# A change to a kernel

A Trainium2 kernel in raw Bass. Each change is traced through the code before it is run; then its result is given, and at the end why.

## The inputs

From the reference program:

~~~python
D_MODEL = 1024
BATCH = 1
SEQ = 2048
DEPTH = 1
DEC_BATCH = 8
DEC_SEQ = 4
PAST_LEN = 4096
PAGE_SIZE = 128
HEAD_DIM = 64
A_HEADS = 4
A_KV_HEADS = 2
A_WINDOW = 128
B_HEADS = 6
B_PATTERNS = ((128, 1), (512, 4), (2048, 16))
B_WINDOW_MAX = 2048
C_HEADS = 6
DECAY_LORA = 64
AAA_LORA = 64
GATE_LORA = 128
D_FF = 4 * D_MODEL
Q_BLOCK = 128
RMS_EPS = 1e-5
GN_EPS = 64e-5
A_Q = A_HEADS * HEAD_DIM
A_KV = A_KV_HEADS * HEAD_DIM
B_W = B_HEADS * HEAD_DIM
C_W = C_HEADS * HEAD_DIM
C_PROJ = 3 * C_W + DECAY_LORA + AAA_LORA + GATE_LORA
IN_COLS = A_Q + 2 * A_KV + 3 * B_W + C_PROJ
MIX_W = A_Q + B_W + C_W
IN_SPLITS = (A_Q, A_Q + A_KV, A_Q + 2 * A_KV, A_Q + 2 * A_KV + B_W,
             A_Q + 2 * A_KV + 2 * B_W, A_Q + 2 * A_KV + 3 * B_W)
C_SPLITS = (C_W, 2 * C_W, 3 * C_W, 3 * C_W + DECAY_LORA, 3 * C_W + DECAY_LORA + AAA_LORA)
kernel_name = 'hybrid_swa_sink_dilated_rwkv7_step'
~~~

The reference program's inputs, by name, type and shape:

~~~text
x_prompt: float32 [1, 2048, 1024]
x_sample: float32 [8, 4, 1024]
cache_a_k: float32 [1, 8, 128, 2, 64]
cache_a_v: float32 [1, 8, 128, 2, 64]
cache_b_k: float32 [1, 8, 2048, 6, 64]
cache_b_v: float32 [1, 8, 2048, 6, 64]
state_c_wkv: float32 [1, 8, 6, 64, 64]
state_c_shift: float32 [1, 8, 1408]
norm1_g: float32 [1, 1024]
norm2_g: float32 [1, 1024]
w_in: float32 [1, 1024, 3072]
w_out: float32 [1, 1024, 1024]
a_sink: float32 [1, 4]
c_mu: float32 [1, 1408]
c_w0: float32 [1, 384]
c_w2: float32 [1, 64, 384]
c_a0: float32 [1, 384]
c_a2: float32 [1, 64, 384]
c_g2: float32 [1, 128, 384]
c_k_k: float32 [1, 384]
c_k_a: float32 [1, 384]
c_r_k: float32 [1, 6, 64]
c_ln_w: float32 [1, 384]
c_ln_b: float32 [1, 384]
mlp_up: float32 [1, 1024, 4096]
mlp_down: float32 [1, 4096, 1024]
final_norm_g: float32 [1024]
~~~

## The kernel

This version passes the check below. Parts that the changes do not touch are left out, as marked.

~~~python
from collections import namedtuple
from contextlib import ExitStack
import numpy as np
import concourse.bass as bass
from concourse import mybir
F32 = mybir.dt.float32
F32R = mybir.dt.float32r
ACT = mybir.ActivationFunctionType
ALU = mybir.AluOpType
AX = mybir.AxisListType
P = 128
D = 1024
KC = D // P
SEQ, NB, NQ = 2048, 8, 4
NS = NB * NQ
T = SEQ + NS
# ... lines 17 to 19 left out
FMB = 20
# ... lines 21 to 23 left out
class Scope:
    def __init__(self, nc, ctx, outer):
        self.nc, self.ctx, self.outer = nc, ctx, outer
    def sb(self, name, shape, dt=F32):
        return self.ctx.enter_context(self.nc.sbuf_tensor(name, shape, dt))
    def ps(self, name, shape):
        return self.ctx.enter_context(self.nc.psum_tensor(name, shape, F32))
    def sem(self, name):
        handle = self.outer.enter_context(self.nc.semaphore(name))
        self.outer.held.append(handle)
        return handle
class Era(ExitStack):
    def __init__(self, nc):
        super().__init__()
        self.nc, self.held = nc, []
# ... lines 39 to 44 left out
def project(nc, outer, xT, g1, ones, w_fm, w_v, projT, vtok):
    with ExitStack() as ctx:
        s = Scope(nc, ctx, outer)
# ... lines 48 to 52 left out
        on = s.sb("p1_ones", [P, P])
        eps = s.sb("p1_eps", [P, 1])
        wr = [s.sb(f"p1_wr{i}", [P, KC, P]) for i in range(2)]
        wh = [s.sb(f"p1_wh{i}", [P, KC, P], F32R) for i in range(2)]
        wl = [s.sb(f"p1_wl{i}", [P, KC, P], F32R) for i in range(2)]
        ob = [s.sb(f"p1_ob{i}", [P, NV]) for i in range(NG)]
        vr = s.sb("p1_vr", [P, SEQ // P + 1])
        with ExitStack() as start:
            xs = [start.enter_context(nc.sbuf_tensor(f"p1_xs{i}", [P, KH, TG], F32)) for i in range(NX)]
# ... lines 62 to 72 left out
        w_in = [s.sem(f"p1_w_in{i}") for i in range(2)]
# ... lines 74 to 81 left out
        w_high = s.sem("p1_w_high")
        w_low = s.sem("p1_w_low")
# ... lines 84 to 90 left out
        NT = SEQ // P + 1
        tiles = [(P * i, P) for i in range(SEQ // P)] + [(SEQ, NS)]
        cols = lambda gi: slice(gi * TG, (gi + 1) * TG)
        raw = lambda gi, k: xs[(2 * gi + k // KH) % NX][:, k % KH, :]
# ... lines 95 to 97 left out
        block = ctx.enter_context(nc.Block())
        @block.sync
        def _(sp):
            def load_w(n):
                if n >= 2:
                    sp.wait_ge(w_low, n - 1)
                if n < FMB:
                    sp.dma_start(wr[n % 2][:, :, :], w_fm[n]).then_inc(w_in[n % 2], 16)
                else:
                    sp.dma_start(flat(wr[n % 2][:, :, :]), vpart(w_v, n - FMB)).then_inc(w_in[n % 2], 16)
            def load_x(gi):
                for h in (2 * gi, 2 * gi + 1):
                    if h >= NX:
                        sp.wait_ge(folded, h - NX + 1)
                    ks = slice(h % 2 * KH, h % 2 * KH + KH)
                    sp.dma_start(xs[h % NX][:, :, :], xT[:, ks, cols(gi)]).then_inc(x_in[h % NX], 16)
            def load_x0(i):
                n = KC // NP0
                ks = slice(i * n, (i + 1) * n)
                sp.dma_start(xs[i * n // KH][:, i * n % KH:i * n % KH + n, :], xT[:, ks, cols(0)]).then_inc(x0_in[i], 16)
# ... lines 118 to 136 left out
            with sp.Fori(1, FMB // 2 - 1) as i:
                for j in range(2):
                    for gi in range(NG):
                        sp.wait_ge(evac, (2 * i + j) * NG + gi + 1)
                        sp.dma_start(projT[2 * i + j, :, cols(gi)], ob[gi][:, 0:TG]).then_inc(stored[gi], 16)
                        if gi == 2:
                            sp.wait_ge(w_low, 2 * i + j + 1)
                            sp.dma_start(wr[j][:, :, :], w_fm[2 * i + j + 2]).then_inc(w_in[j], 16)
# ... lines 145 to 156 left out
        def passes(pe, out, wh_, wl_, mh, ml, k):
            pe.matmul(out, wh_, mh, start=(k == 0), stop=False)
            pe.matmul(out, wh_, ml, start=False, stop=False)
            return pe.matmul(out, wl_, mh, start=False, stop=(k == KC - 1))
        @block.tensor
        def _(pe):
# ... lines 163 to 168 left out
            def product(j, gi, b, fresh=False):
                for k in range(KC):
                    if fresh:
                        pe.wait_ge(h_low, gi * KC + k + 1)
                    mm = passes(pe, bank[b][:, 0:TG], wh[j][:, k, :], wl[j][:, k, :],
                                xh[:, k, cols(gi)], xl[:, k, cols(gi)], k)
                mm.then_inc(block_done, 1)
            for gi in range(NG):
                for b in range(2):
                    pe.wait_ge(w_low, b + 1)
# ... lines 179 to 186 left out
            for b in (2, 3):
                pe.wait_ge(w_low, b + 1)
# ... lines 189 to 198 left out
            with pe.Fori(2, FMB // 2) as i:
                for j in range(2):
                    pe.wait_ge(w_low, 2 * i + j + 1)
# ... lines 202 to 204 left out
            pe.wait_ge(w_low, FMB + VP)
# ... lines 206 to 213 left out
        def _(act):
            def high_x(gi, k):
# ... lines 216 to 221 left out
                act.activation(xh[:, k, cols(gi)], raw(gi, k), ACT.Copy, scale=g[:, k:k + 1]).then_inc(h_high, 1)
            def high_w(n):
                act.wait_ge(w_in[n % 2], 16 * (n // 2 + 1))
                if n >= 2:
                    act.wait_ge(block_done, 9 if n == 2 else (n - 1) * NG + 1)
                act.activation(wh[n % 2][:, :, :], wr[n % 2][:, :, :], ACT.Copy).then_inc(w_high, 1)
# ... lines 228 to 231 left out
            def root(gi):
                act.wait_ge(summed, gi + 1)
                act.activation(rs[:, cols(gi)], sbank[:, 0:TG], ACT.Sqrt, bias=eps[:, 0:1], scale=1.0 / D).then_inc(rooted, 1)
# ... lines 235 to 251 left out
            with act.Fori(2, FMB // 2) as i:
                for j in range(2):
                    act.wait_ge(w_in[j], 16 * (i + 1))
                    act.wait_ge(block_done, (2 * i + j - 1) * NG + 1)
                    act.activation(wh[j][:, :, :], wr[j][:, :, :], ACT.Copy).then_inc(w_high, 1)
            for i in range(VP):
                n = FMB + i
                act.wait_ge(w_in[n % 2], 16 * (n // 2 + 1))
                act.activation(vpart(wvh, i), flat(wr[n % 2][:, :, :]), ACT.Copy).then_inc(w_high, 1)
        @block.vector
        def _(dve):
            def low_x(gi, k):
                dve.wait_ge(h_high, gi * KC + k + 1)
                dve.scalar_tensor_tensor(out=xl[:, k, cols(gi)], in0=raw(gi, k), scalar=g[:, k:k + 1],
                                         in1=xh[:, k, cols(gi)].bitcast(F32), op0=ALU.mult, op1=ALU.subtract).then_inc(h_low, 1)
            def low_w(n, j):
                dve.wait_ge(w_high, n + 1)
                dve.tensor_tensor(wl[j][:, :, :], wr[j][:, :, :], wh[j][:, :, :].bitcast(F32),
                                  ALU.subtract).then_inc(w_low, 1)
# ... lines 271 to 278 left out
            def block_out(b):
                for gi in range(NG):
# ... lines 281 to 283 left out
                    if gi < VP and b + 1 == FMB:
                        v = FMB + gi
                        dve.wait_ge(w_high, v + 1)
                        dve.tensor_tensor(vpart(wvl, gi), flat(wr[v % 2][:, :, :]), vpart(wvh, gi).bitcast(F32),
                                          ALU.subtract).then_inc(w_low, 1)
# ... lines 289 to 314 left out
            with dve.Fori(2, FMB // 2 - 1) as i:
                for j in range(2):
                    for gi in range(NG):
# ... lines 318 to 320 left out
                        if gi == 0:
                            dve.wait_ge(w_high, 2 * i + j + 2)
                            dve.tensor_tensor(wl[1 - j][:, :, :], wr[1 - j][:, :, :], wh[1 - j][:, :, :].bitcast(F32),
                                              ALU.subtract).then_inc(w_low, 1)
# ... lines 325 to 342 left out
TQ = SEQ // P
# ... lines 344 to 351 left out
CK = SEQ // NCL
def prompt_attention(nc, outer, projT, vtok, mask_w, mask_0, sinks, ident, mixT):
# ... lines 354 to 371 left out
    with ExitStack() as ctx:
        s = Scope(nc, ctx, outer)
        qr = s.sb("p2_qr", [P, SEQ])
        q = [s.sb(f"p2_q{i}", [P, SEQ]) for i in range(2)]
        k = [s.sb(f"p2_k{i}", [P, SEQ]) for i in range(2)]
        kc = [s.sb(f"p2_kc{i}", [P, SEQ]) for i in range(2)]
# ... lines 378 to 430 left out
        block = ctx.enter_context(nc.Block())
        hp = lambda h: slice(HD * h, HD * (h + 1))
        cq = lambda g: slice(CQ * g, CQ * (g + 1))
        quarter = lambda c: slice(CK * c, CK * (c + 1))
# ... lines 435 to 444 left out
        def _(sp):
# ... lines 446 to 449 left out
            def load_k(u):
# ... lines 451 to 454 left out
                if u < A_PAIRS:
                    lo = CK if u == 0 else 0
                    for h in range(2):
                        sp.dma_start(k[u % 2][hp(h), lo:SEQ], projT[KB[u], hp(u), lo:SEQ]).then_inc(k_in[u % 2], 16)
                else:
                    sp.dma_start(k[u % 2][:, :], projT[KB[u], :, 0:SEQ]).then_inc(k_in[u % 2], 16)
            def load_v(u):
                if u >= 2:
                    wait_super(sp, NCL * (u - 1) - 1)
                if u < A_PAIRS:
                    sp.dma_start(v[u % 2][:, :, 0:HD],
                                 vtok[0:SEQ, hp(u)].rearrange("(t p) c -> p t c", p=P)).then_inc(v_in[u % 2], 16)
                else:
                    cols = slice(P * (u - A_PAIRS + 1), P * (u - A_PAIRS + 2))
                    sp.dma_start(v[u % 2][:, :, :],
                                 vtok[0:SEQ, cols].rearrange("(t p) c -> p t c", p=P)).then_inc(v_in[u % 2], 16)
# ... lines 471 to 473 left out
            def store(n):
                sp.wait_ge(o_copied, n + 1)
                sp.dma_start(mixT[n // NCL, :, quarter(n % NCL)], mo[n % NMO][:, :]).then_inc(m_stored[n % NMO], 16)
# ... lines 477 to 482 left out
            sp.dma_start(idt[:, :], ident).then_inc(consts_in, 16)
# ... lines 484 to 501 left out
        def _(pool):
            def sort(u, c):
# ... lines 504 to 506 left out
                part = slice(NCL * c, NCL * (c + 1))
                pool.tensor_copy(q[u % 2][:, :].rearrange("p (t g i) -> p t g i", g=NCL, i=CQ)[:, part],
                                 qr[:, :].rearrange("p (t i g) -> p t g i", g=NCL, i=CQ)[:, part]).then_inc(q_sorted, 1)
                if u >= A_PAIRS:
                    if c == 0:
                        pool.wait_ge(k_in[u % 2], k_value(u))
                    ks = slice(P * c, P * (c + 1))
                    pool.tensor_copy(kc[u % 2][:, :].rearrange("p (g s) -> p g s", g=NCL)[:, :, ks],
                                     k[u % 2][:, :].rearrange("p (s g) -> p g s", g=NCL)[:, :, ks]).then_inc(k_sorted, 1)
# ... lines 516 to 531 left out
        def _(pe):
# ... lines 533 to 590 left out
            def near_v(m):
# ... lines 592 to 598 left out
                for j in range(nn):
                    for h in range(2):
                        vh = slice(0, HD) if u < A_PAIRS else hp(h)
# ... lines 602 to 664 left out
        def _(act):
# ... lines 666 to 676 left out
            def copy_turn(m, i):
# ... lines 678 to 681 left out
                act.activation(into, out_of, ACT.Copy).then_inc(s_copied, 1)
            act.wait_ge(consts_in, 64)
            def copy_rec(sup):
# ... lines 685 to 687 left out
                act.activation(rsb[sup % 2][:, :, :, :], rbank[:, :, :, :], ACT.Copy).then_inc(r_copied, 1)
# ... lines 689 to 781 left out
    both = np.arange(2 * P)[None, :]
# ... lines 783 to 791 left out
def offset_count(dist, patterns):
    count = sum(((dist >= 0) & (dist <= win) & (dist % d == 0)).astype(np.float64) for win, d in patterns)
    return np.where(count > 0, np.log(np.maximum(count, 1)) / SCALE, -1e30)
# ... lines 795 to 803 left out
def sample_attention(nc, outer, projT, vtok, kbT, vb, kaT, va, mask_b, mask_a, sink_a, ident, mixT):
    RB, RA = 6 * NQ, 4 * NQ
    NBUF = 3
    with ExitStack() as ctx:
        s = Scope(nc, ctx, outer)
# ... lines 809 to 860 left out
        block = ctx.enter_context(nc.Block())
        half = lambda h: slice(HD * h, HD * h + HD)
        consts = ([(qa[half(u), h, :], projT[u, half(h), SEQ:T]) for u in range(2) for h in range(2)]
                  + [(qb[:, :, :], projT[3:6, :, SEQ:T].rearrange("u p t -> p u t")),
                     (kn[:, :, :], projT[6:9, :, SEQ:T].rearrange("u p t -> p u t")), (kna[:, :], projT[2, :, SEQ:T]),
                     (vn[:, :, :], vtok[SEQ:T, :].rearrange("(b q) c -> q b c", q=NQ)), (mb[:, :], mask_b),
                     (idt[:, :], ident)])
        consts_a = [(kca[:, :, :], kaT), (vca[:, :, :], va), (ma[:, :, :], mask_a), (ska[:, :, :], sink_a)]
        @block.sync
        def _(sp):
            for dst, src in consts:
                sp.dma_start(dst, src).then_inc(c_in, 16)
            for b in range(NB):
                if b == 2:
                    for dst, src in consts_a:
                        sp.dma_start(dst, src).then_inc(a_in, 16)
# ... lines 877 to 882 left out
            sp.dma_start(mixT[0:PAIRS, :, SEQ:T].rearrange("u p t -> p u t"), mo[:, :, :]).then_inc(stored, 16)
# ... lines 884 to 941 left out
        def _(act):
            for b in range(NB):
# ... lines 944 to 951 left out
                act.activation(pt[b % 2][:, 0:NTB, :], tbank[:, 0:NTB, :], ACT.Copy)
                act.activation(pt[b % 2][0:NQ, NTB, :], tbank[0:NQ, NTB, :], ACT.Copy).then_inc(t_copied, 1)
# ... lines 954 to 956 left out
        def _(dve):
# ... lines 958 to 1009 left out
            dve.tensor_tensor(ra[:, :, :], ra[:, :, :], per_row(0), ALU.subtract).then_inc(a_step, 1)
# ... lines 1011 to 1040 left out
class Steps:
    def __init__(self, sem):
        self.sem, self.number, self.count, self.rehearse = sem, {}, 0, True
    def done(self, instruction, name, seg):
        self.count += 1
        if self.rehearse:
            self.number[name, seg] = self.count
        else:
            assert self.number[name, seg] == self.count, (name, seg)
            instruction.then_inc(self.sem, 1)
    def wait(self, eng, name, seg):
        if not isinstance(eng, Rehearsal) and (name, seg) in self.number:
            eng.wait_ge(self.sem, self.number[name, seg])
# ... lines 1054 to 1060 stand in the diff
    nseg = 1 if sample else SEQ // W
    nch = W // C
    nc_ = 1 if sample else 2
    ngr = nch // nc_
    U = nc_ * NP3
    levels = [2] if sample else [2, 4, 8, 16, 32]
    parts = [slice(0, C), slice(HD, HD + C)] if sample else [slice(0, P)]
    half = lambda h: slice(HD * h, HD * h + HD)
    rows = lambda h: slice(HD * h, HD * h + C)
    with ExitStack() as ctx:
        s = Scope(nc, ctx, outer)
# ... lines 1072 to 1077 left out
        NPAR = 1 if sample else 2
        lw, av, kk, tA, tB, cs, Dp, Di, kp, yc = map(
            big, ("lw", "av", "kk", "tA", "tB", "cs", "Dp", "Di", "kp", "yc"))
        De_, be_, ka_, bv_, y_ = (several(x, NPAR) for x in ("De", "be", "ka", "bv", "y"))
        gg_ = several("gg", 1 if sample else 3)
        zs_ = [s.sb(n_(f"zs{i}"), [P, NZ, W]) for i in range(NPAR)]
        ar_ = [s.sb(n_(f"ar{i}"), [P, NP3, nch, 2, C]) for i in range(NPAR)]
        sh0 = s.sb(n_("sh0"), [P, NZ, nb, 1]) if sample else None
        znew = s.sb(n_("znew"), [P, NZ, W]) if sample else None
        am = s.sb(n_("am"), [P, NP3, NB, C]) if sample else None
        vm = s.sb(n_("vm"), [P, NP3, NB, HD]) if sample else None
        um = s.sb(n_("um"), [P, NP3, NB, HD]) if sample else None
# ... lines 1090 to 1094 left out
        g2 = s.sb(n_("g2"), [P, 384])
# ... lines 1096 to 1110 left out
        rm = s.sb(n_("rm"), [P, NB]) if sample else None
# ... lines 1112 to 1120 left out
        NS0 = 1 if sample else 2
# ... lines 1122 to 1128 left out
        shift_in = s.sem(n_("shift_in")) if sample else None
        stored = s.sem(n_("stored"))
        V = Steps(s.sem(n_("vector_step")))
        S = Steps(s.sem(n_("scalar_step")))
        E = Steps(s.sem(n_("tensor_step")))
        G = Steps(s.sem(n_("pool_step")))
        zeroed = s.sem(n_("zeroed"))
        MU, W0, A0, KK, KA, LNW, LNB, RK = 0, 11, 14, 17, 20, 23, 26, 29
        pv = lambda base, p, sl=slice(0, P): par[sl, base + p:base + p + 1]
        consts = [(par[:, :], cst["par"]), (hsum[:, :], cst["hsum"]), (hback[:, :, :], cst["hback"]), (w2[:, :], wts["w2"]), (g2[:, :], wts["g2"]), (hones[:, :], cst["hones"]),
                  (hmean[:, :], cst["hmean"]), (id64[:, :], cst["id64"]), (mAB[:, :, :], cst[tag + "AB"]),
                  (mT1[:, :], cst[tag + "T1"]), (mM1[:, :], cst[tag + "M1"]), (idU[:, :], cst[tag + "I"]),
                  (mL[:, :, :], cst[tag + "L"]), (scm[:, :], cst[tag + "scan"])]
        if sample:
            consts += [(rm[:, :], cst["rowmask"]), (S0[:, 0], state0)]
# ... lines 1144 to 1146 left out
        hops = [] if sample else [(c, k) for c in range(nc_) for k in ("rhs", "u", "y")]
# ... lines 1148 to 1173 left out
        def tensor_walk(e):
# ... lines 1175 to 1177 left out
            def prepare(seg, i):
# ... lines 1179 to 1189 left out
                if i == 3:
                    W_(S, "av", seg); W_(G, "sgate", seg)
                    for p in range(NP3):
                        mm = e.matmul(pb[:, p, :], g2[:, p * P:(p + 1) * P], sg[:, :], start=True, stop=True)
# ... lines 1194 to 1265 left out
            def levels_of(seg, g, between, after):
# ... lines 1267 to 1303 left out
                col = lambda u: slice(u * C, (u + 1) * C)
                for l in range(LL):
                    if l:
                        W_(V, ("t", g, l - 1), seg)
                    else:
                        W_(S, ("tok", g, 1), seg); W_(G, ("tt2", g), seg); W_(V, ("T2", g), seg)
                    W_(G, ("ml", g, l), seg)
# ... lines 1311 to 1329 left out
            def special():
                if not sample:
# ... lines 1332 to 1362 left out
        def scalar_walk(e):
            W_ = lambda st, name, seg: st.wait(e, name, seg)
            cols_ = lambda ap, c: ap[:, c * NP3:(c + 1) * NP3]
            def prepare(seg, i):
# ... lines 1367 to 1382 left out
                if i == 4:
                    W_(E, "g_pre", seg); W_(V, "out", seg - 3)
                    S.done(e.activation(gg[:, :, :], pb[:, :, :], ACT.Copy), "gg", seg)
                    W_(V, "cprev", seg); W_(V, ("state", nch - 1), seg - 2); W_(V, "kappa", seg - 1)
                    S.done(e.activation(De[:, :, :], cs[:, :, :], ACT.Exp, scale=-DECAY), "De", seg)
                    S.done(e.activation(Dp[:, :, :], lw[:, :, :], ACT.Exp, scale=-DECAY), "Dp", seg)
                    S.done(e.activation(Di[:, :, :], cs[:, :, :], ACT.Exp, scale=DECAY), "Di", seg)
# ... lines 1390 to 1395 stand in the diff
                    S.done(e.activation(tB[:, :, :], yc[:, :, :], ACT.Square), "ysq", seg)
                if i == 7:
                    W_(E, "var", seg); W_(E, "vback", seg - 1)
                    S.done(e.activation(vsum[:, :], pb[0:96, 0, :], ACT.Sqrt, bias=cc[0:96, 0:1], scale=1.0 / HD), "sd", seg)
            def hop(seg, g, c, k):
                gc = g * nc_ + c
                pc, ps = (gc - 1, seg) if gc else (nch - 1, seg - 1)
                W_(E, (k, gc), seg)
                if k == "rhs":
                    W_(E, ("u", pc), ps)
                    S.done(e.activation(rh[:, :, :], bank(3, NP3, HD), ACT.Copy), ("rhs", gc), seg)
                elif k == "u":
                    W_(E, ("y", pc), ps)
                    S.done(e.activation(uu[:, :, :], bank(4, NP3, HD), ACT.Copy), ("u", gc), seg)
                else:
                    W_(V, "yc", seg - 2)
                    S.done(e.activation(y_[seg % NPAR][:, :, gc * C:(gc + 1) * C], bank(3, NP3, C), ACT.Copy), ("y", gc), seg)
            def levels_of(seg, g, between, after):
                pg = (seg * ngr + g) % 2
                pgr, pse = (g - 1, seg) if g else (ngr - 1, seg - 1)
                for i, b in enumerate((2, 0, 1)):
                    W_(E, ("tok", g, i), seg)
                    for sl in parts:
                        a = e.activation(tok[sl, pg, i], q[b][sl, 0:U * HD].rearrange("p (u w) -> p u w", u=U), ACT.Copy)
                    S.done(a, ("tok", g, i), seg)
                for l in range(LL):
                    W_(E, ("yl", g, l), seg); W_(E, ("dtt", *((g, l - 1) if l else (pgr, LL - 1))), seg if l else pse)
                    for sl in parts:
                        a = e.activation(Ys[sl], packed(0, sl), ACT.Copy)
# ... lines 1425 to 1427 left out
            def special():
                if not sample:
                    return
                W_(E, ("rhs", 0), 0)
                for sl in parts:
                    a = e.activation(rh[sl], q[3][sl, 0:NP3 * HD].rearrange("p (u w) -> p u w", u=NP3), ACT.Copy)
                S.done(a, ("rhs", 0), 0)
                W_(E, ("u", 0), 0)
                for sl in parts:
                    a = e.activation(uu[sl], q[4][sl, 0:NP3 * HD].rearrange("p (u w) -> p u w", u=NP3), ACT.Copy)
                S.done(a, ("u", 0), 0)
                W_(E, ("y", 0), 0)
                S.done(e.activation(y_[0][:, :, 0:C], bank(3, NP3, C), ACT.Copy), ("y", 0), 0)
            walk(levels_of, hop, prepare, finish, special)
        def vector_walk(e):
# ... lines 1443 to 1445 left out
            def prepare(seg, i):
                zs, De, be, ka, bv, ar = (x[seg % NPAR] for x in (zs_, De_, be_, ka_, bv_, ar_))
                own = lambda name: W_(V, name, seg)
                if i == 0:
                    if sample:
# ... lines 1451 to 1455 left out
                    W_(G, "shift", seg)
# ... lines 1457 to 1471 left out
                if i == 3:
                    W_(G, "lw", seg); W_(S, "Di", seg - 1)
                    for p in range(NP3):
                        i_ = e.tensor_tensor_scan(cs[:, p, :], scm[:, :], lw[:, p, :], 0.0, ALU.mult, ALU.add)
                    V.done(i_, "scan", seg)
                    own("scan")
                    V.done(e.tensor_tensor(lw[:, :, :], cs[:, :, :], lw[:, :, :], ALU.subtract), "cprev", seg)
# ... lines 1479 to 1513 left out
            def finish(seg, i):
                own = lambda name: W_(V, name, seg)
                if i == 6:
# ... lines 1517 to 1519 left out
                    V.done(e.tensor_tensor(yc[:, :, :], y_[seg % NPAR][:, :, :], pb[:, :, :], ALU.subtract), "yc", seg)
# ... lines 1521 to 1546 left out
            def levels_of(seg, g, between, after):
# ... lines 1548 to 1551 left out
                for c in range(nc_):
                    gc = g * nc_ + c
                    W_(E, ("gab", gc), seg)
                    if c == 0:
                        W_(E, ("y", old[1] * nc_ + last_c), old[0]); W_(G, ("ml", pgr, LL - 1), pse)
# ... lines 1557 to 1570 left out
                W_(G, ("tt2", g), seg)
# ... lines 1572 to 1586 left out
            def special():
                if not sample:
# ... lines 1589 to 1615 left out
        def pool_walk(e):
            W_ = lambda st, name, seg: st.wait(e, name, seg)
            nothing = lambda *a: None
            def prepare(seg, i):
                if i == 0:
                    if sample:
# ... lines 1622 to 1628 left out
                    G.done(e.tensor_tensor(zs[:, :, :].rearrange("p z (b q) -> p z b q", b=nb) if sample else zs[:, :, :],
                                           z[:, :, :, 0:nq] if sample else z[:, :, 0, 0:nq],
                                           z[:, :, :, 1:nq + 1] if sample else z[:, :, 0, 1:nq + 1], ALU.subtract), "shift", seg)
                if i == 1:
                    W_(S, "sgate", seg)
                    G.done(e.tensor_scalar(sg[:, :], sg[:, :], 0.5, 0.5, ALU.mult, ALU.add), "sgate", seg)
                if i == 2:
                    W_(S, "lw", seg)
                    G.done(e.tensor_scalar(lw[:, :, :], lw[:, :, :], 0.5, 0.5, ALU.mult, ALU.add), "lw", seg)
            def levels_of(seg, g, between, after):
# ... lines 1639 to 1643 left out
                part = lambda c: slice(c * NP3, (c + 1) * NP3)
                for c in range(nc_):
# ... lines 1646 to 1650 left out
                    G.done(i, ("tt1", g, c), seg)
                    for sl in parts:
                        i = e.tensor_tensor(ML[sl, 0, part(c)], mt(sl, c), many(mL[sl, 0], NP3), ALU.mult)
                    if c == last_c:
                        G.done(i, ("ml", g, 0), seg)
                    W_(G, ("tt1", g, c), seg)
                    for sl in parts:
                        i = e.tensor_tensor(Tt[sl, pg, part(c)], Tt[sl, pg, part(c)], many(idU[sl], NP3), ALU.add)
                G.done(i, ("tt2", g), seg)
                for l in range(1, LL):
# ... lines 1661 to 1664 left out
                    G.done(i, ("ml", g, l), seg)
# ... lines 1666 to 1668 left out
        walks = ((tensor_walk, E), (scalar_walk, S), (vector_walk, V), (pool_walk, G))
        for program, steps in walks:
            program(Rehearsal())
        for _, steps in walks:
            steps.rehearse, steps.count = False, 0
        block = ctx.enter_context(nc.Block())
        @block.sync
        def _(sp):
            def store(seg):
                V.wait(sp, "out", seg)
                sp.dma_start(mixT[:, :, col0 + W * seg:col0 + W * (seg + 1)].rearrange("k p t -> p k t"), yc[:, :, :]).then_inc(stored, 16)
            if sample:
                sp.dma_start(znew[:, :, :], src[:, :, SEQ:T].rearrange("z p t -> p z t")).then_inc(z_in, 16)
                sp.dma_start(sh0[:, :, :, :], shift0).then_inc(shift_in, 16)
            else:
# ... lines 1684 to 1689 stand in the diff
                    sp.dma_start(z[:, :, 0, 1:nq + 1], src[:, :, W * seg:W * (seg + 1)].rearrange("z p t -> p z t")).then_inc(z_in, 16)
                if seg > 1:
                    store(seg - 2)
            for seg in range(max(nseg - 2, 0), nseg):
                store(seg)
            V.wait(sp, ("state", nch - 1), nseg - 1)
            sp.dma_start(state_out, S1[:, :, :, :] if sample else S0[:, nch % 2]).then_inc(stored, 16)
# ... lines 1697 to 1708 left out
        def _(dve):
# ... lines 1710 to 1713 left out
            if not sample:
# ... lines 1715 to 1720 left out
            if sample:
                dve.memset(am[:, :, :, :].rearrange("p a b c -> p (a b c)"), 0.0).then_inc(zeroed, 1)
            else:
                dve.memset(S0[:, 0].rearrange("p a b v -> p (a b v)"), 0.0).then_inc(zeroed, 1)
            vector_walk(dve)
        @block.gpsimd
        def _(pool):
# ... lines 1728 to 1733 stand in the diff
        i = np.arange(P)[:, None] % HD
        j = np.arange(C)[None, :]
        live = (i < C) & (i // group == j // group)
        below = lambda a, b, n: (a // (2 * n) == b // (2 * n)) & (a // n % 2 == 0) & (b // n % 2 == 1)
        f32 = lambda m: np.ascontiguousarray(m.astype(np.float32))
        out[tag + "AB"] = f32(np.stack([live & (i < j), live & (i <= j)], 1))
# ... lines 1740 to 1743 left out
        out[tag + "scan"] = f32(np.arange(W)[None] % group != 0 + 0 * np.arange(P)[:, None])
    same = (np.arange(P)[:, None] // HD == np.arange(P)[None, :] // HD).astype(np.float32)
    out["hones"], out["hmean"] = same, same / HD
    out["hsum"] = (np.arange(P)[:, None] // HD == np.arange(32)[None, :]).astype(np.float32)
    strip = np.arange(96)[:, None, None] - 32 * np.arange(NP3)[None, :, None]
    out["hback"] = (strip == np.arange(P)[None, None, :] // HD).astype(np.float32)
# ... lines 1750 to 1770 stand in the diff
        st = s.sb("p5_stat", [P, 4, 2])
        ht = [s.sb(f"p5_h{i}", [P, KC, P]) for i in range(2)]
        acc = [[s.ps(f"p5_acc{i}{h}", [P, 512]) for h in range(2)] for i in range(2)]
# ... lines 1774 to 1786 stand in the diff
        inverted = s.sem("p5_inverted")
        scaled = s.sem("p5_scaled")
        turned = s.sem("p5_turned")
        h_out = s.sem("p5_h_out")
        x_stored = [s.sem(f"p5_x_stored{i}") for i in range(2)]
        h_stored = [s.sem(f"p5_h_stored{i}") for i in range(2)]
        block = ctx.enter_context(nc.Block())
        @block.sync
        def _(sp):
            def load_mix(t):
                r0, n = tiles[t]
                if t >= 2:
                    sp.wait_ge(m_low, t - 1)
                sp.dma_start(m[t % 2][:, :, 0:n], mixT[:, :, r0:r0 + n].rearrange("k p n -> p k n")).then_inc(mix_in[t % 2], 16)
            def load_x(t):
                r0, n = tiles[t]
                if t >= 2:
# ... lines 1804 to 1813 stand in the diff
            sp.dma_start(idt[:, :], ident).then_inc(consts_in, 16)
            load_mix(2)
            for t, (r0, n) in enumerate(tiles):
                sp.wait_ge(added, t + 1)
                sp.dma_start(x2[r0:r0 + n, :], xt[t % 2][0:n, :]).then_inc(x_stored[t % 2], 16)
                if t + 2 < NT:
                    load_x(t + 2)
                if t + 3 < NT:
                    load_mix(t + 3)
                sp.wait_ge(h_out, t + 1)
                sp.dma_start(h2T[:, :, r0:r0 + n].rearrange("k p n -> p k n"), ht[t % 2][:, :, 0:n]).then_inc(h_stored[t % 2], 16)
# ... lines 1825 to 1828 left out
        def _(pe):
            def turn(t):
                if t == 0:
                    pe.wait_ge(consts_in, 32)
                n = tiles[t][1]
                pe.wait_ge(scaled, t + 1)
                if t:
                    pe.wait_ge(h_out, t)
# ... lines 1837 to 1850 stand in the diff
                        pe.matmul(o, high, wl[:, k, cols], start=False, stop=False)
                        mm = pe.matmul(o, low, wh[:, k, cols], start=False, stop=(k == KC - 1))
                mm.then_inc(producted, 1)
                if t:
                    turn(t - 1)
            turn(NT - 1)
        @block.scalar
        def _(act):
            def high_m(t):
                n = tiles[t][1]
                act.wait_ge(mix_in[t % 2], 16 * (t // 2 + 1))
                if t >= 2:
# ... lines 1863 to 1873 stand in the diff
                act.wait_ge(added, t + 1)
                act.activation(junk[0:n, :], xt[t % 2][0:n, :], ACT.Square,
                               accum_out=st[0:n, 0, t % 2:t % 2 + 1]).then_inc(stat_step, 1)
                act.wait_ge(stat_step, 2 * t + 1)
                act.activation(st[0:n, 1, t % 2:t % 2 + 1], st[0:n, 0, t % 2:t % 2 + 1], ACT.Sqrt,
                               bias=eps[0:n, 0:1], scale=1.0 / D).then_inc(stat_step, 1)
# ... lines 1880 to 1882 left out
                act.activation(xn[t % 2][0:n, :], xt[t % 2][0:n, :], ACT.Copy,
                               scale=st[0:n, 2, t % 2:t % 2 + 1]).then_inc(scaled, 1)
        @block.vector
        def _(dve):
            dve.memset(eps[:, :], EPS).then_inc(eps_set, 1)
            def low_m(t):
                n = tiles[t][1]
# ... lines 1890 to 1901 stand in the diff
                dve.wait_ge(turned, t + 1)
                if t >= 2:
                    dve.wait_ge(h_stored[t % 2], 16 * (t // 2))
                for k in range(KC):
                    c = dve.tensor_scalar(ht[t % 2][:, k, 0:n], tp[k // 4][:, k % 4, 0:n], g[:, k:k + 1], None, ALU.mult)
                c.then_inc(h_out, 1)
            for t, (r0, n) in enumerate(tiles):
                if t + 1 < NT and t:
                    low_m(t + 1)
# ... lines 1911 to 1933 left out
def mlp(nc, outer, h2T, x2, w_up, w_dn, fg, sel, y_out):
    W = SEQ // 2 + NS
    NT, ND, NR = SEQ // 2 // P, 4, 3
    NU = 2 * NT
    halves = [Half(0, 0, [(0, 512), (512, 512)], False, 0, 0, 0),
              Half(1, SEQ // 2, [(0, 352), (352, 352), (704, 352)], True, FFB, NSUP * NU, FFB * 2)]
# ... lines 1940 to 1943 left out
    with ExitStack() as ctx:
        s = Scope(nc, ctx, outer)
# ... lines 1946 to 1949 left out
        y = s.sb(n_("y"), [P, NT, D])
# ... lines 1951 to 1957 left out
        wdr = s.sb(n_("wdr"), [P, 2, D])
        wdh = s.sb(n_("wdh"), [P, 2, D], F32R)
        wdl = s.sb(n_("wdl"), [P, 2, D], F32R)
        r = s.sb(n_("r"), [P, 2, 512])
        sq = s.sb(n_("sq"), [P, 2, 512])
        fgb = s.sb(n_("fg"), [P, D])
# ... lines 1964 to 1998 left out
        block = ctx.enter_context(nc.Block())
# ... lines 2000 to 2005 left out
        def _(sp):
            def load_h(H, k):
# ... lines 2008 to 2011 left out
                sp.dma_start(hr[n % NR][:, 0:w], h2T[k, :, H.c0:H.c0 + w]).then_inc(h_in[n % NR], 16)
# ... lines 2013 to 2030 left out
            for a in range(NT):
                sp.dma_start(y[:, a, :], x2[P * a:P * a + P, :]).then_inc(y_in, 16)
            sp.dma_start(fgb[:, :], fg).then_inc(fg_in, 16)
            sp.dma_start(pick[:, :, :], sel).then_inc(fg_in, 16)
            for h in range(2):
                sp.dma_start(yt[64 * h:64 * h + NS, :], x2[SEQ:T, h * 512:(h + 1) * 512]).then_inc(tail_in, 16)
# ... lines 2037 to 2054 left out
            for a in range(NT):
                sp.wait_ge(out_st[a], 16)
                sp.dma_start(y[:, a, :], x2[second.c0 + P * a:second.c0 + P * a + P, :]).then_inc(y_in, 16)
# ... lines 2058 to 2068 left out
            for n, a in enumerate(finals):
                sp.wait_ge(normed, NT + n + 1)
                if a == NT:
                    sp.dma_start(y_out[SEQ:T, :], ys(a)).then_inc(tail_st, 16)
# ... lines 2073 to 2078 left out
        def passes(pe, out, wh, wl, mh, ml, first, last):
            pe.matmul(out, wh, mh, start=first, stop=False)
            pe.matmul(out, wh, ml, start=False, stop=False)
            return pe.matmul(out, wl, mh, start=False, stop=last)
        @block.tensor
        def _(pe):
# ... lines 2085 to 2137 left out
            for H in halves:
                def body(sup, par=None):
# ... lines 2140 to 2142 left out
                    if not start:
                        down(H, sup - 1, 1 - par, isinstance(sup, int) and sup == 1)
# ... lines 2145 to 2147 left out
        def _(act):
            def high_h(H, k):
# ... lines 2150 to 2153 left out
                act.activation(hh[:, k, 0:width(H)], hr[n % NR][:, 0:width(H)], ACT.Copy).then_inc(h_high, 1)
            def high_up(H, sup, j, free):
# ... lines 2156 to 2158 left out
                act.activation(wuh[:, j], wur[:, j], ACT.Copy).then_inc(wu_high, 1)
# ... lines 2160 to 2170 left out
            def body_of(H):
                def body(sup, par=None):
# ... lines 2173 to 2177 left out
                    if not (isinstance(sup, int) and sup < 2):
# ... lines 2179 to 2189 left out
                    for j in range(SUP):
                        act.wait_ge(wd_in[j], (H.block0 // SUP + sup + 1) * 16)
                        act.activation(wdh[:, j], wdr[:, j], ACT.Copy).then_inc(wd_high, 1)
                return body
            def square(a, n):
# ... lines 2195 to 2197 left out
                act.activation(hr[0][0:m, 0:D], ys(a)[0:m], ACT.Square, accum_out=st[0:m, 0, a:a + 1]).then_inc(squared, 1)
# ... lines 2199 to 2202 left out
            def body_first(sup, par=None):
                if par is None and sup == NSUP - 1:
# ... lines 2205 to 2212 left out
                    for j in range(SUP):
                        act.wait_ge(wd_in[j], (sup + 1) * 16)
                        act.activation(wdh[:, j], wdr[:, j], ACT.Copy).then_inc(wd_high, 1)
# ... lines 2216 to 2224 left out
            act.activation(st[:, 1, 0:NT], st[:, 0, 0:NT], ACT.Sqrt, bias=eps[:, 0:1], scale=1.0 / D).then_inc(rooted, 1)
            super_loop(act, body_of(second))
            for n, a in enumerate(finals):
# ... lines 2228 to 2235 left out
                act.activation(st[0:m, 1, a:a + 1], st[0:m, 0, a:a + 1], ACT.Sqrt,
                               bias=eps[0:m, 0:1], scale=1.0 / D).then_inc(rooted, 1)
        @block.vector
        def _(dve):
            def low_h(H, k):
# ... lines 2241 to 2243 left out
                dve.tensor_tensor(hl[:, k, 0:w], hr[n % NR][:, 0:w], hh[:, k, 0:w].bitcast(F32), ALU.subtract).then_inc(h_low, 1)
            def low_up(H, sup, j):
                dve.wait_ge(wu_high, blocks(H, sup, j) + 1)
                dve.tensor_tensor(wul[:, j], wur[:, j], wuh[:, j].bitcast(F32), ALU.subtract).then_inc(wu_low, 1)
            def low_down(H, sup):
                for j in range(SUP):
                    dve.wait_ge(wd_high, blocks(H, sup, j) + 1)
                    dve.tensor_tensor(wdl[:, j], wdr[:, j], wdh[:, j].bitcast(F32), ALU.subtract).then_inc(wd_low, 1)
            def low_u(H, sup, j, par, start):
                ng = len(H.groups)
                for g, (g0, n) in enumerate(H.groups):
# ... lines 2255 to 2265 left out
                    dve.tensor_tensor(ul[:, par, j, g0:g0 + n], sq[:, q, 0:n], uh[:, par, j, g0:g0 + n].bitcast(F32),
                                      ALU.subtract).then_inc(u_low, 1)
# ... lines 2268 to 2295 left out
            def body_of(H):
                def body(sup, par=None):
# ... lines 2298 to 2308 left out
                    if not start:
                        each = (lambda a: low_h(second, a)) if last and H.index == 0 else None
                        add_down(H, sup - 1, isinstance(sup, int) and sup == 1, each)
# ... lines 2312 to 2341 left out
def decoder_trunk(nc, A):
    mixT = nc.dram_tensor("mixT", (KC, P, T), F32).ap()
    x2 = nc.dram_tensor("x2", (T, D), F32).ap()
    h2T = nc.dram_tensor("h2T", (KC, P, T), F32).ap()
    cst = {k[4:]: v for k, v in A.items() if k.startswith("cst_")}
    wts = {"w2": A["lora"], "g2": A["c_g2"]}
    with Era(nc) as outer:
        project(nc, outer, A["xT"], A["g1"], A["cst_ones"], A["w_fm"], A["w_v"], A["projT"], A["vtok"])
        prompt_attention(nc, outer, A["projT"], A["vtok"], A["cst_mask_w"], A["cst_mask_0"], A["sinks"],
                         A["cst_ident"], mixT)
        sample_attention(nc, outer, A["projT"], A["vtok"], A["kbT"], A["vb"], A["kaT"], A["va"], A["cst_mask_b"],
                         A["cst_mask_a"], A["sink_a"], A["cst_ident"], mixT)
        outer.clear()
# ... lines 2355 to 2362 stand in the diff
    from concourse.bass_utils import run_bass_kernel_spmd as run
    I = {k: np.asarray(v) for k, v in inputs.items()}
    nc = bacc.Bacc("TRN2", target_bir_lowering=False, num_devices=1)
    arrays, A = {}, {}
    def give(name, a):
        a = np.ascontiguousarray(a)
        arrays[name] = a
        A[name] = nc.dram_tensor(name, a.shape, mybir.dt.from_np(a.dtype), kind="ExternalInput").ap()
    cols = lambda a, n: a.reshape(n, P).T
    x = np.concatenate([I["x_prompt"][0], I["x_sample"].reshape(NS, D)], 0)
# ... lines 2373 to 2375 left out
    give("g2", cols(I["norm2_g"][0], KC))
    give("fg", np.broadcast_to(I["final_norm_g"][None], (P, D)))
    w_in = I["w_in"][0].reshape(KC, P, 24, P)
    v_blocks = [3, 10, 11, 12]
    give("w_fm", w_in[:, :, [b for b in range(24) if b not in v_blocks]].transpose(2, 1, 0, 3))
    give("w_v", w_in[:, :, v_blocks].transpose(1, 0, 2, 3).reshape(P, KC, NV))
    give("w_o", I["w_out"][0].reshape(KC, P, D).transpose(1, 0, 2))
    give("w_up", I["mlp_up"][0].reshape(KC, P, FFB, P).transpose(2, 1, 0, 3))
    give("w_dn", I["mlp_down"][0].reshape(FFB, P, D))
# ... lines 2385 to 2396 left out
    give("shift0", I["state_c_shift"][0].reshape(NB, NZ, P).transpose(2, 1, 0)[..., None])
    give("state0", I["state_c_wkv"][0].reshape(NB, NP3, 2, HD, HD).transpose(2, 4, 1, 0, 3).reshape(P, NP3, NB, HD))
# ... lines 2399 to 2402 left out
    for name, a in dict(rwkv_constants(), ones=np.ones((P, P), np.float32), ident=np.eye(P, dtype=np.float32),
# ... lines 2404 to 2406 left out
    for name, shape in (("y", (T, D)), ("projT", (FMB, P, T)), ("vtok", (T, NV)), ("state_p", (P, NP3, 1, HD)),
                        ("state_s", (P, NP3, NB, HD))):
        A[name] = nc.dram_tensor("out_" + name, shape, F32, kind="ExternalOutput").ap()
    decoder_trunk(nc, A)
# ... lines 2411 to 2418 left out
    ka, kb, zc = slice(2, 3), slice(6, 9), slice(ZC0, FMB)
    return (y[:SEQ].reshape(1, SEQ, D), y[SEQ:].reshape(NB, NQ, D),
            rows(ka, SEQ - P, SEQ, 1, 1, P, 2, HD), values(0, P, SEQ - P, SEQ, 1, 1, P, 2, HD),
            rows(kb, 0, SEQ, 1, 1, SEQ, 6, HD), values(P, NV, 0, SEQ, 1, 1, SEQ, 6, HD),
            state(r["out_state_p"], 1), rows(zc, SEQ - 1, SEQ, 1, 1, NZ * P),
            rows(ka, SEQ, T, 1, NB, NQ, 2, HD), values(0, P, SEQ, T, 1, NB, NQ, 2, HD),
            rows(kb, SEQ, T, 1, NB, NQ, 6, HD), values(P, NV, SEQ, T, 1, NB, NQ, 6, HD),
            state(r["out_state_s"], NB),
            np.ascontiguousarray(rows(zc, SEQ, T, NB, NQ, NZ * P)[:, NQ - 1]).reshape(1, NB, NZ * P))
~~~

## The check

Each version is built for the chip and then run in the instruction-level simulator with its race detector on. The run must end, and the outputs must be finite and agree with the reference within bounds. A version can fail by a data race, a semaphore race, a deadlock, NaN or inf, wrong values, a read of memory that it has not written, or a refusal by the build. The simulator fills memory that was never written with NaN and refuses most reads of bytes that still belong to an earlier tile.

## Change 1, to the kernel above

~~~diff
--- before.py
+++ after.py
@@ -1054,7 +1054,7 @@
 class Rehearsal:
     def __getattr__(self, name):
         return lambda *a, **k: self
-def rwkv(nc, outer, tag, sample, src, shift0, state0, cst, wts, mixT, col0, state_out):
+def rwkv(nc, outer, tag, sample, src, shift0, state0, cst, wts, mixT, col0, state_out, ahead=None):
     nb, nq = (NB, NQ) if sample else (1, 256)
     W = nb * nq
     C = NS if sample else 64
@@ -1390,6 +1390,9 @@
                 if i == 5:
                     W_(V, "ssmax", seg)
                     S.done(e.activation(ksum[:, :], ksum[:, :], ACT.Sqrt), "sroot", seg)
+                if i in (6, 7, 8, 9) and ahead and not isinstance(e, Rehearsal):
+                    for k in (2 * i - 12, 2 * i - 11):
+                        ahead.high(e, k)
             def finish(seg, i):
                 if i == 6:
                     W_(V, "yc", seg); W_(E, "kksum", seg + 2)
@@ -1684,6 +1687,8 @@
                 sp.dma_start(z[:, :, 0, 1:nq + 1], src[:, :, 0:W].rearrange("z p t -> p z t")).then_inc(z_in, 16)
             for dst, src_ in consts:
                 sp.dma_start(dst, src_).then_inc(c_in, 16)
+            if ahead:
+                ahead.load(sp)
             for seg in range(nseg):
                 if seg:
                     V.wait(sp, "carry", seg - 1)
@@ -1728,6 +1733,10 @@
             pool.wait_ge(c_in, 16 * len(consts))
             pool.wait_ge(zeroed, 1)
             pool_walk(pool)
+            if ahead:
+                pool.wait_ge(G.sem, G.count)
+                for k in range(KC):
+                    ahead.low(pool, k)
 def rwkv_constants():
     out = {}
     for tag, C, group, U, levels, W in (("cp", 64, 64, 6, [2, 4, 8, 16, 32], 256), ("cs", NS, NQ, 3, [2], NS)):
@@ -1750,21 +1759,51 @@
     out["id64"] = (np.arange(P)[:, None] % HD == np.arange(HD)[None, :]).astype(np.float32)
     out["rowmask"] = (np.arange(P)[:, None] % HD // NQ == np.arange(NB)[None, :]).astype(np.float32)
     return out
-def out_project(nc, outer, mixT, xtok, w_o, g2, ident, x2, h2T):
+class OutWeights:
+    def __init__(self, nc, ctx, outer, mixT, w_o):
+        s = Scope(nc, ctx, outer)
+        self.wh = s.sb("p5_wh", [P, KC, D], F32R)
+        self.wl = s.sb("p5_wl", [P, KC, D], F32R)
+        self.m = [s.sb(f"p5_mix{i}", [P, KC, P]) for i in range(2)]
+        self.mh = [s.sb(f"p5_mh{i}", [P, KC, P], F32R) for i in range(2)]
+        self.ml = [s.sb(f"p5_ml{i}", [P, KC, P], F32R) for i in range(2)]
+        self.w_in = [s.sem(f"p5_w_in{i}") for i in range(KC)]
+        self.w_high = s.sem("p5_w_high")
+        self.w_low = s.sem("p5_w_low")
+        self.mix_in = [s.sem(f"p5_mix_in{i}") for i in range(2)]
+        self.m_high = s.sem("p5_m_high")
+        self.m_low = s.sem("p5_m_low")
+        self.mixT, self.w_o = mixT, w_o
+    def staging(self, nc, ctx, outer):
+        self.wr = Scope(nc, ctx, outer).sb("p5_wr", [P, KC, D])
+    def load(self, sp):
+        for k in range(KC):
+            sp.dma_start(self.wr[:, k, :], self.w_o[:, k, :]).then_inc(self.w_in[k], 16)
+        for t in range(2):
+            sp.dma_start(self.m[t][:, :, :], self.mixT[:, :, P * t:P * (t + 1)].rearrange("k p n -> p k n")).then_inc(self.mix_in[t], 16)
+    def high(self, act, k):
+        act.wait_ge(self.w_in[k], 16)
+        act.activation(self.wh[:, k, :], self.wr[:, k, :], ACT.Copy).then_inc(self.w_high, 1)
+        if k < 2:
+            act.wait_ge(self.mix_in[k], 16)
+            act.activation(self.mh[k][:, :, :], self.m[k][:, :, :], ACT.Copy).then_inc(self.m_high, 1)
+    def low(self, pool, k):
+        pool.wait_ge(self.w_high, k + 1)
+        pool.tensor_tensor(self.wl[:, k, :], self.wr[:, k, :], self.wh[:, k, :].bitcast(F32), ALU.subtract).then_inc(self.w_low, 1)
+        if k < 2:
+            pool.wait_ge(self.m_high, k + 1)
+            pool.tensor_tensor(self.ml[k][:, :, :], self.m[k][:, :, :], self.mh[k][:, :, :].bitcast(F32),
+                               ALU.subtract).then_inc(self.m_low, 1)
+def out_project(nc, outer, ahead, mixT, xtok, g2, ident, x2, h2T):
     NT = SEQ // P + 1
     tiles = [(P * i, P) for i in range(SEQ // P)] + [(SEQ, NS)]
     with ExitStack() as ctx:
         s = Scope(nc, ctx, outer)
-        WP = 2
-        wr = [s.sb(f"p5_wr{i}", [P, KC // WP, D]) for i in range(WP)]
-        wh = s.sb("p5_wh", [P, KC, D], F32R)
-        wl = s.sb("p5_wl", [P, KC, D], F32R)
+        wh, wl, m, mh, ml = ahead.wh, ahead.wl, ahead.m, ahead.mh, ahead.ml
+        w_low, mix_in, m_high, m_low = ahead.w_low, ahead.mix_in, ahead.m_high, ahead.m_low
         g = s.sb("p5_g", [P, KC])
         idt = s.sb("p5_ident", [P, P])
         eps = s.sb("p5_eps", [P, 1])
-        m = [s.sb(f"p5_mix{i}", [P, KC, P]) for i in range(2)]
-        mh = [s.sb(f"p5_mh{i}", [P, KC, P], F32R) for i in range(2)]
-        ml = [s.sb(f"p5_ml{i}", [P, KC, P], F32R) for i in range(2)]
         xt = [s.sb(f"p5_x{i}", [P, D]) for i in range(2)]
         junk = s.sb("p5_junk", [P, D])
         xn = [s.sb(f"p5_xn{i}", [P, D]) for i in range(2)]
@@ -1774,13 +1813,7 @@
         tp = [s.ps(f"p5_tp{h}", [P, 4, P]) for h in range(2)]
         consts_in = s.sem("p5_consts_in")
         eps_set = s.sem("p5_eps_set")
-        w_in = [s.sem(f"p5_w_in{i}") for i in range(WP)]
-        w_high = s.sem("p5_w_high")
-        w_low = s.sem("p5_w_low")
-        mix_in = [s.sem(f"p5_mix_in{i}") for i in range(2)]
         x_in = [s.sem(f"p5_x_in{i}") for i in range(2)]
-        m_high = s.sem("p5_m_high")
-        m_low = s.sem("p5_m_low")
         producted = s.sem("p5_producted")
         added = s.sem("p5_added")
         stat_step = s.sem("p5_stat_step")
@@ -1804,10 +1837,6 @@
                     sp.wait_ge(scaled, t - 1)
                     sp.wait_ge(x_stored[t % 2], 16 * (t // 2))
                 sp.dma_start(xt[t % 2][0:n, :], xtok[r0:r0 + n, :]).then_inc(x_in[t % 2], 16)
-            load_mix(0)
-            for i in range(WP):
-                sp.dma_start(wr[i][:, :, :], w_o[:, i * KC // WP:(i + 1) * KC // WP, :]).then_inc(w_in[i], 16)
-            load_mix(1)
             load_x(0)
             load_x(1)
             sp.dma_start(g[:, :], g2).then_inc(consts_in, 16)
@@ -1837,14 +1866,13 @@
                 for k in range(KC):
                     tr = pe.transpose(tp[k // 4][:, k % 4, 0:n], xn[t % 2][0:n, k * P:(k + 1) * P], idt[0:n, 0:n])
                 tr.then_inc(turned, 1)
+            pe.wait_ge(w_low, KC)
             for t, (r0, n) in enumerate(tiles):
                 pe.wait_ge(m_low, t + 1)
                 if t >= 2:
                     pe.wait_ge(added, t - 1)
                 for h in range(2):
                     for k in range(KC):
-                        if t == 0 and h == 0 and k % (KC // WP) == 0:
-                            pe.wait_ge(w_low, k * WP // KC + 1)
                         o, cols = acc[t % 2][h][0:n, :], slice(h * 512, (h + 1) * 512)
                         high, low = mh[t % 2][:, k, 0:n], ml[t % 2][:, k, 0:n]
                         pe.matmul(o, high, wh[:, k, cols], start=(k == 0), stop=False)
@@ -1863,11 +1891,6 @@
                     act.wait_ge(producted, t - 1)
                 act.activation(mh[t % 2][:, :, 0:n], m[t % 2][:, :, 0:n], ACT.Copy).then_inc(m_high, 1)
             act.wait_ge(eps_set, 1)
-            high_m(0)
-            for i in range(WP):
-                act.wait_ge(w_in[i], 16)
-                act.activation(wh[:, i * KC // WP:(i + 1) * KC // WP, :], wr[i][:, :, :], ACT.Copy).then_inc(w_high, 1)
-            high_m(1)
             for t, (r0, n) in enumerate(tiles):
                 if t + 1 < NT and t:
                     high_m(t + 1)
@@ -1890,12 +1913,6 @@
                 dve.wait_ge(m_high, t + 1)
                 dve.tensor_tensor(ml[t % 2][:, :, 0:n], m[t % 2][:, :, 0:n], mh[t % 2][:, :, 0:n].bitcast(F32),
                                   ALU.subtract).then_inc(m_low, 1)
-            low_m(0)
-            for i in range(WP):
-                dve.wait_ge(w_high, i + 1)
-                ks = slice(i * KC // WP, (i + 1) * KC // WP)
-                dve.tensor_tensor(wl[:, ks, :], wr[i][:, :, :], wh[:, ks, :].bitcast(F32), ALU.subtract).then_inc(w_low, 1)
-            low_m(1)
             dve.wait_ge(consts_in, 32)
             def copy_out(t):
                 n = tiles[t][1]
@@ -2355,8 +2372,12 @@
     with Era(nc) as outer:
         zc, mixC = A["projT"][ZC0:FMB], mixT[PAIRS:KC]
         rwkv(nc, outer, "cp", False, zc, None, None, cst, wts, mixC, 0, A["state_p"])
-        rwkv(nc, outer, "cs", True, zc, A["shift0"], A["state0"], cst, wts, mixC, SEQ, A["state_s"])
-        out_project(nc, outer, mixT, A["x"], A["w_o"], A["g2"], A["cst_ident"], x2, h2T)
+        with ExitStack() as kept:
+            ahead = OutWeights(nc, kept, outer, mixT, A["w_o"])
+            with ExitStack() as raw:
+                ahead.staging(nc, raw, outer)
+                rwkv(nc, outer, "cs", True, zc, A["shift0"], A["state0"], cst, wts, mixC, SEQ, A["state_s"], ahead)
+            out_project(nc, outer, ahead, mixT, A["x"], A["g2"], A["cst_ident"], x2, h2T)
         mlp(nc, outer, h2T, x2, A["w_up"], A["w_dn"], A["fg"], A["cst_sel"], A["y"])
 def kernel(**inputs):
     import concourse.bacc as bacc
~~~

### Trace

1. Hunks in order.
- Line 1057: `rwkv` gains `ahead=None`.
- Scalar `prepare`: for i = 6..9, `ahead.high(e, k)` with k = 2i-12, 2i-11.
- `sp` in `rwkv`: `ahead.load(sp)` after the constants.
- Pool: after `pool_walk`, a wait on `G.sem`, then `ahead.low(pool, k)` for k = 0..7.
- `OutWeights`: `wh`, `wl`, `m`, `mh`, `ml`, staging `wr`, and semaphores `w_in[8]`, `w_high`, `w_low`, `mix_in[2]`, `m_high`, `m_low`.
- `out_project`: these allocations, the first loads, `high_m(0/1)`, `low_m(0/1)` and the weight split go. PE gets `pe.wait_ge(w_low, KC)` in place of two chunk waits.
- Trunk: two nested stacks, `kept` around both calls, `raw` around the sample `rwkv` only.

2. Arguments. The new call `out_project(nc, outer, ahead, mixT, A["x"], A["g2"], A["cst_ident"], x2, h2T)` matches the new signature. The call of `rwkv` with `ahead` last matches too. The "cp" call leaves it None, so every added branch is skipped there. `w_o` is held by `self.w_o`. The unpacked names cover those still used in `out_project`: `wh, wl, m, mh, ml, w_low, mix_in, m_high, m_low`. The printed remaining lines use no `wr`, `w_in` or `w_high`.

3. Space. Per partition, `wh` and `wl` are 8·1024·4 = 32 KiB each; `m`, `mh`, `ml` are 6·4 = 24 KiB; `wr` is 32 KiB. That is 120 KiB beside the sample `rwkv`. There W = 32, so a `[P, NP3, W]` tensor is 384 B, while `vm`, `um` and a `[P, 3, 8, 64]` state are 6 KiB each. Printed large items come to a few tens of KiB. The Trainium skill's SBUF page gives about 208 KiB usable, so there is wide room. `out_project` now holds 32 KiB less than before. Semaphores grow by six, `w_in` going from 2 to 8; the full count in the era is not printed.

4. Are calls of `high` complete? k: i=6 gives 0,1; i=7 gives 2,3; i=8 gives 4,5; i=9 gives 6,7. The sample has `nseg = 1`, so one segment is prepared and each k comes once. Whether `prepare` is called with i up to 9 lies in left-out lines (`walk`). If it stopped before 9, the pool would wait for `w_high` 8 for ever. The printed lines neither confirm nor deny this; it remains a residual risk.

5. Rehearsal. `not isinstance(e, Rehearsal)` keeps the helper out of the dry run. `high` increments `w_high` and `m_high`, never `S.sem`, so `S.count` and the numbers asserted in `Steps.done` are unchanged.

6. Could scalar stall others in a circle? `high` waits `w_in[k] >= 16` and, for k < 2, `mix_in[k] >= 16`. The DMAs are issued by `ahead.load(sp)` before `V.wait(sp, "carry", ...)` and before any store. They need nothing from scalar. `high` also waits for no pool or PE event. Pool `low` sits after `pool_walk`, so it cannot hold back a G step that scalar needs. No cycle.

7. DMA semaphores. Each `w_in[k]` gets one DMA, value 16. Each `mix_in[t]` gets one, value 16. No two DMAs in flight share one, so a partial-count pass cannot occur.

8. Source bytes. `m[0]` and `m[1]` read `mixT` columns 0..127 and 128..255, all 8 row blocks. Rows `PAIRS:KC` are written by "cp" stores of seg 0; rows below that by the first era. The sample `rwkv` writes columns from 2048 only, disjoint. Is the "cp" store complete? `store` increments `stored`; the final wait is in left-out lines 1697 to 1708. The sample call immediately reuses SBUF which held `yc`, the source of those stores, so the passing code already depends on their completion before the next block. Its exact line cannot be read here.

9. `low`, k=0: waits `w_high >= 1`, reads `wr[:,0]`, `wh[:,0]`, writes `wl[:,0]`; then waits `m_high >= 1`, computes `ml[0]`. Scalar order is w0, m0, w1, m1, w2 ... w7, so `w_high` k+1 and `m_high` k+1 name the right producers. k=4 waits 5, k=7 waits 8. All operands are SBUF, which GpSimd may touch; no PSUM. Is an F32R output allowed there? The vector engine made the same subtraction with that dtype; the Trainium skill does not say anything against it on GpSimd, nor does it affirm it, so a builder refusal stays possible.

10. `pool.wait_ge(G.sem, G.count)`: after the real walk `G.count` is the number of `then_inc(self.sem, 1)` increments, so it is reachable and met only when all of them have fired.

11. Removed waits in `out_project`. PE's chunk waits `w_low >= 1, 2` are replaced by `w_low >= 8`, exactly the pool's total. At t=0 PE waits `m_low >= 1`, at t=1 `>= 2`, both supplied by pool. For t=2, `load_mix(2)` waits `m_low >= 1`: pool has finished reading `m[0]`, and scalar before that. `high_m(2)` waits `mix_in[0] >= 32`: 16 from `load`, 16 from the new load. It also waits `producted >= 1`, freeing `mh[0]`. `low_m(2)` waits `m_high >= 3`: two from the sample block plus one. Last t=16: `mix_in[0] >= 144`, nine loads of the even slot (0,2,...,16). Matches.

12. `m_low` now has two incrementing engines. Vector's first increment needs `m_high >= 3`, which needs `producted >= 1`, which needs PE past `w_low >= 8`; pool's `w_low` 8 comes behind both of its `m_low` increments on the one queue, with `w_high` waits between them. A wait for 1 or 2 cannot be met by vector's increment in their place.

13. Staging reuse. After `raw` closes, `xt` and later buffers may lie over `wr` (32 + 512 + 4 bytes, then 8 KiB of `xt`, over k = 0..2). `load_x(0)` writes by DMA with no semaphore on pool's reads of `wr`. What separates them is the end of the `rwkv` Block. The Trainium skill says a trailing sequencer instruction does not show completion, while a drain does; whether the block's end drains is not printed. The structure of consecutive blocks sharing SBUF makes this a question of the boundary itself. If it drains, pool's reads are over. `ht[1]` may reach k=7's first bytes but is written only after PE passed `w_low >= 8`. The persistent `wh`, `wl`, `mh`, `ml` are in `kept` and are not reassigned.

14. Values. Every split is the same high copy and residual as before, in the same matmul order, with `mh` still stationary. Only the engine doing the residual differs, and it subtracts in fp32. No numeric drift is expected beyond rounding.

15. Weighing. No fault follows from a printed line. The riskiest new access is the reuse of `wr` under `xt`, closed only by the Block boundary, with PE's reads closed by `pe.wait_ge(w_low, KC)`. Next are the range of `prepare` and the F32R output on GpSimd. The forecast is that the version passes.

Verdict before the run: it passes the check (chance of passing: 79 in 100).

### Result

The version passed the check. It also gave the right result on a Trainium2 chip.

## Why change 1 passed

A near version failed with a data race:

~~~text
RaceCondition: Serialization hazard (Pool instruction with Q7 core 0 reading SBUF partitions 64-79 then Pool instruction with Q7 core 4 reading SBUF partitions 64-79): the earlier instruction is Pool instruction #475 and engine Pool is only synchronized with Pool instructions through #471 when the current instruction issues; two Q7 cores both reading, or both writing, the same 16 SBUF partitions at the same time can corrupt data and hang the Pool engine (seen on trn2 hardware). Make the Pool engine wait for the earlier instruction's completion before it issues the current one.
Earlier instruction:
[cut]
~~~

From that version to this one:

~~~diff
--- before.py
+++ after.py
@@ -1735,4 +1735,5 @@
             pool_walk(pool)
             if ahead:
+                pool.wait_ge(G.sem, G.count)
                 for k in range(KC):
                     ahead.low(pool, k)
~~~

The easiest place to break is the handover on the Pool queue from `pool_walk(pool)` to `ahead.low(pool, k)`. In the sample call `C = NS`, so `parts` is partitions 0-31 and 64-95, and the walk's last printed operation runs over `for sl in parts`, ending with an operand that starts at 64. The message has core 0 reading 64-79, so cores are counted from the operand's start, and core 0 serves 64-79 there. `ahead.low` uses operands that start at 0, where core 4 serves 64-79.

The message names exactly this pair of cores and partitions. The earlier one, Pool #475, is likely the walk's last `Tt[sl, pg, part(c)]` add; the later one is likely the first `ahead.low` subtraction. Pool was synchronized only through #471.

`pool.wait_ge(G.sem, G.count)` closes it. `G.done(i, ...)` puts the increment on the last slice's instruction, so reaching the full count means that instruction has completed. The later `low` operations all start at partition 0 and keep one core map, so they need no such wait.

The GPSIMD page adds that consecutive Pool instructions are no barrier between cores.

The trace in hindsight. The forecast was right, but no step closed the near version's hazard. Step 10 showed only that the wait on `G.count` is reachable and exact; it never asked what the wait protects, and step 9 did not compare the start-64 operands of the walk with the start-0 operands of `low`. 

Steps 4, 8 and 13 rested on left-out lines or the Block boundary. The pass settles, for the check, that `prepare` reaches 9 and that the reuse of `wr` under `xt` draws no race report; step 9's F32R output on GpSimd was accepted by the build, and the chip gave the right result.

To carry over. When Pool work is appended behind a walk whose operands start at another partition, compare which Q7 core serves each 16 partitions on both sides. Where they differ, look for a wait on completion of the earlier instruction, even if no data passes between them.
